# A change to a kernel

A Trainium2 kernel in raw Bass. Each change is traced through the code before it is run; then its result is given, and at the end why.

## The inputs

From the reference program:

~~~python
D_MODEL = 1024
BATCH = 1
SEQ = 1024
DEPTH = 1
DEC_BATCH = 1
DEC_SEQ = 32
PAST_LEN = 1024
CHUNK = 64
N_HEADS = 16
N_KV_HEADS = 4
HEAD_DIM = 64
GROUP = N_HEADS // N_KV_HEADS
WINDOW = 128
N_BACK_CHUNKS = WINDOW // CHUNK
D_ATTN = N_HEADS * HEAD_DIM
D_KV = N_KV_HEADS * HEAD_DIM
D_LRU = D_MODEL
N_LRU_BLOCKS = 16
LRU_BLOCK = D_LRU // N_LRU_BLOCKS
LRU_C = 8.0
LRU_CONV_W = 4
D_FF = 3 * D_MODEL
FFN_CONV_W = 3
N_BRANCH = 2
D_IN = 2 * D_LRU + D_ATTN + 2 * D_KV + N_BRANCH * D_MODEL
IN_SPLITS = [D_LRU, 2 * D_LRU, 2 * D_LRU + D_ATTN, 2 * D_LRU + D_ATTN + D_KV, 2 * D_LRU + D_ATTN + 2 * D_KV]
EPS = 1e-6
NEG = -1e30
kernel_name = "hawk_swa_sink_convffn_stream"
~~~

The reference program's inputs, by name, type and shape:

~~~text
x_prompt: float32 [1, 1024, 1024]
x_sample: float32 [1, 32, 1024]
state_lru_conv: float32 [1, 1, 3, 1024]
state_lru_h: float32 [1, 1, 1024]
cache_k: float32 [1, 1, 128, 4, 64]
cache_v: float32 [1, 1, 128, 4, 64]
state_ffn_conv: float32 [1, 1, 2, 3072]
g_mix: float32 [1, 1024]
w_in: float32 [1, 1024, 5632]
b_gate: float32 [1, 2048]
w_lru_conv: float32 [1, 4, 1024]
b_lru_conv: float32 [1, 1024]
w_lru_a: float32 [1, 16, 64, 64]
b_lru_a: float32 [1, 1024]
w_lru_i: float32 [1, 16, 64, 64]
b_lru_i: float32 [1, 1024]
lru_lambda: float32 [1, 1024]
g_q: float32 [1, 64]
g_k: float32 [1, 64]
attn_sink: float32 [1, 16]
w_br_lru: float32 [1, 1024, 1024]
w_br_attn: float32 [1, 1024, 1024]
w_out: float32 [1, 1024, 1024]
g_ffn: float32 [1, 1024]
w_up: float32 [1, 1024, 6144]
w_ffn_conv: float32 [1, 3, 3072]
b_ffn_conv: float32 [1, 3072]
w_down: float32 [1, 3072, 1024]
~~~

## The kernel

This version passes the check below. Parts that the changes do not touch are left out, as marked.

~~~python
from contextlib import ExitStack
import concourse.bass as bass
import numpy as np
from concourse import mybir
F32 = mybir.dt.float32
F32R = mybir.dt.float32r
ACT = mybir.ActivationFunctionType
ALU = mybir.AluOpType
AXX = mybir.AxisListType.X
P = 128
DM, SEQ, DSEQ, PAD = 1024, 1024, 32, 4
NKV, HD, CHUNK, WIN = 4, 64, 64, 128
DFF = 3 * DM
KT = DM // P
FT = DFF // P
SMP = SEQ + PAD
T = SMP + DSEQ
CHUNKS = [(0, 354), (354, 354), (708, 352)]
NC = SEQ // CHUNK
# ... lines 20 to 22 left out
PAIR_Q1 = 4
PAIR_G = 6
PAIR_B = PAIR_G + KT // 2
# ... lines 26 to 33 left out
def out_before(p):
    return 3 * (p if p <= PAIR_V else p - 1)
# ... lines 36 to 76 left out
def build(nc, xT, W, wab, vecs, mats, kc, vc, yT, o_lconv, o_h, o_fconv, o_kp, o_ks, o_vp, o_vs):
    ctx = ExitStack()
    with ctx:
        def sem(name):
            return ctx.enter_context(nc.semaphore(name))
        base = [(nc.sbuf_base + 63) // 64 * 64]
        end = nc.sbuf_usable_end
        def place(name, shape, dt, at=None):
            size = 4 * int(np.prod(shape[1:]))
            if at is None:
                at = base[0]
# ... lines 88 to 90 left out
        def sb(name, shape, dt=F32, at=None):
            return place(name, shape, dt, at)[0]
        FULL = [P, KT, T]
        x_hi, _ = place("x_hi", FULL, F32R)
        x_lo, _ = place("x_lo", FULL, F32R)
        c_hi, at_c = place("c_hi", FULL, F32R)
        d_lo, at_d = place("d_lo", FULL, F32R)
        act_lo, at_e = place("act_lo", FULL, F32R)
        resid = sb("resid", FULL, F32, at_c)
        sqsum = sb("sqsum", FULL, F32, at_d)
        merged = sb("merged", FULL, F32, at_e)
        act_hi = sb("act_hi", FULL, F32R, at_d)
        irms = resid[:, 7, :]
        def by_token(t):
            return t.rearrange("p r t -> p (r t)").rearrange("p (t r) -> p t r", r=4)
        q_rows = [by_token(sqsum[:, 4:8, :]), by_token(merged[:, 0:4, :])]
        q_sq = [by_token(resid[:, 0:4, :]), by_token(resid[:, 4:8, :])]
# ... lines 108 to 113 stand in the diff
            w_raw.append(r)
            w_lo.append(sb(f"w_lo{s}", [P, DM], F32R, at))
            w_hi.append(sb(f"w_hi{s}", [P, DM], F32R))
        vec = sb("vec", [P, NVEC])
        mat = sb("mat", [P, 3, P])
        ident, ones, bones = mat[:, 0, :], mat[:, 1, :], mat[:, 2, :]
        halfb = sb("halfb", [P, 4 * KT])
        lamc = sb("lamc", [P, 2, KT])
        lam_t = sb("lam_t", [P, 5, KT])
        st_lconv = sb("st_lconv", [P, KT, 2, LRU_HIST])
        st_h = sb("st_h", [P, KT, 2])
        st_fconv = sb("st_fconv", [P, FT, 2, FFN_HIST])
# ... lines 126 to 133 left out
        FA = sb("FA", [P, T])
        FI = sb("FI", [P, T])
        FS = sb("FS", [P, T])
        XC = [sb(f"XC{i}", [P, 354]) for i in range(3)]
        wabs = sb("wabs", [P, 2, P])
        at = [tr]
        def ta(name, shape):
            size = 4 * int(np.prod(shape[1:]))
            t = sb(name, shape, F32, at[0])
            at[0] += (size + 31) // 32 * 32
# ... lines 144 to 155 stand in the diff
        at = [tr]
        GB = ta("GB", [P, FFN_HIST + T])
        GC = [ta(f"GC{i}", [P, 354]) for i in range(3)]
        GV = [ta(f"GV{i}", [P, 354]) for i in range(3)]
        at = [tr]
        nacc = ta("nacc", [P, T])
        nst = ta("nst", [P, 4, 2 * len(NORM_BLOCKS)])
        dg = ta("dg", [P, len(NORM_BLOCKS), P])
        ntmp = [ta(f"ntmp{i}", [P, 354]) for i in range(4)]
        bankpair = [ctx.enter_context(nc.psum_tensor(f"banks{b}", [P, 2, 512], F32)) for b in range(4)]
        bank = [bankpair[b // 2][:, b % 2, :] for b in range(8)]
        XB, YB = bank[0:3], bank[3:6]
        def V(name, i=0, n=1):
            a, _ = VEC[name]
            return vec[:, a + i:a + i + n]
# ... lines 171 to 187 left out
        x_done, y_done = sem("x_done"), sem("y_done")
        x_act, y_act = sem("x_freed_by_act"), sem("y_freed_by_act")
        x_dve, y_dve = sem("x_freed_by_dve"), sem("y_freed_by_dve")
        act_c, dve_c = sem("act_chain"), sem("dve_chain")
        s_eps, s_exp_lam, s_lamc = sem("eps_set"), sem("exp_lambda"), sem("lambda_ready")
# ... lines 193 to 195 left out
        h_ps, h_rt, h_rdy = (sem(f"heads_norm_{x}") for x in ("psum", "root", "ready"))
        a_sink = sem("att_sink_less_top")
        v_done, v_free = sem("v_done"), sem("v_freed")
        a_kc, a_qs, a_qrt, a_S, a_stat, a_exp, a_nrm, a_T, a_ev, a_O, a_hi, a_lo = (
            sem(f"att_{x}") for x in ("cached_k_scaled", "q_sums", "q_roots", "scores", "stats", "exp", "normalised", "transposed",
# ... lines 201 to 207 left out
        s_out = sem("outputs_stored")
        s_own = [sem(f"own_{x}") for x in ("pool", "pe", "act")]
        block = ctx.enter_context(nc.Block())
        NB = NC + 1
        BLOCKS = 2 * NB
        def block_of(g):
            return divmod(g, NB)
        def groups_of(b):
            if b == NC:
                return [(0, P, NC // 2), (P, P, None)]
# ... lines 218 to 224 stand in the diff
            if b == NC:
                return 2 * P - WIN - DSEQ, WIN + DSEQ
            return (0, min(b + 1, 3) * CHUNK) if b % 2 == 0 else ((P, P) if b == 1 else (CHUNK, 3 * CHUNK))
        def columns(b):
            return slice(SMP, T) if b == NC else slice(b * CHUNK, (b + 1) * CHUNK)
        def queries(t, e, b, u):
            t0 = SMP if b == NC else b * CHUNK + u * DSEQ
# ... lines 232 to 249 stand in the diff
                for h in range(2):
                    kk = slice(h * KT // 2, (h + 1) * KT // 2)
                    sp.dma_start(resid[:, kk, c0:c0 + cn], xT[kk, :, c0:c0 + cn].rearrange("k p n -> p k n")).then_inc(s_x[2 * n + h], 16)
                if n == 0:
                    sp.dma_start(mat[:, :, :], mats).then_inc(s_vec, 16)
                    sp.dma_start(vec[:, :], vecs).then_inc(s_vec, 16)
                    sp.dma_start(w_raw[0][:, :], W[0]).then_inc(wx_loaded, 16)
# ... lines 257 to 264 left out
            sp.dma_start(o_lconv, st_lconv[:, :, :, :]).then_inc(s_out, 16)
            sp.dma_start(o_h, st_h[:, :, :]).then_inc(s_out, 16)
            sp.wait_ge(f_lo, 3 * FT)
            sp.dma_start(o_fconv, st_fconv[:, :, :, :]).then_inc(s_out, 16)
            for k in range(KT):
                sp.wait_ge(x_dve if k % 2 == 0 else y_dve, (X_END if k % 2 == 0 else Y_END) - 3 * (KT // 2 - 1 - k // 2))
                sp.dma_start(yT[k], resid[:, k, :]).then_inc(s_out, 16)
            sp.wait_ge(s_out, 16 * (6 + 3 + KT))
        @block.gpsimd
        def _(pool):
# ... lines 275 to 283 left out
            def norm(which):
                for n, (c0, cn) in enumerate(CHUNKS):
                    with pool.Fori(0, 2) as i:
                        for h in range(1, 4):
                            pool.wait_ge(n_hi, i * 4 + (KT * (3 * which + n) + h + 1))
                            pool.sem_inc(s_own[0], 1)
                            nc.gpsimd.tensor_tensor(row(x_lo, i * 4 + h, c0, cn), ntmp[h][:, 0:cn],
                                                    row(x_hi, i * 4 + h, c0, cn).bitcast(F32), ALU.subtract).then_inc(n_lop, 1)
# ... lines 292 to 303 left out
        def _(pe):
            def chunk(s, n, hi, lo, before=None, to=None, ks=range(KT)):
                cc, cn = CHUNKS[n]
                out = bank[3 * s + n if to is None else to]
                for k in ks:
                    if before is not None:
                        before(k)
                    for j, (w, x) in enumerate(((w_hi, hi), (w_hi, lo), (w_lo, hi))):
                        last = nc.tensor.matmul(out[:, 0:cn], w[s][:, k * P:(k + 1) * P], x[:, k, cc:cc + cn],
                                                start=(k == 0 and j == 0), stop=(k == KT - 1 and j == 2))
                if ks[-1] == KT - 1:
                    last.then_inc(x_done if s == 0 else y_done, 1)
            def tile(s, i, p0, hi, lo, free=None, freed=None, before=None, after=None):
                pe.wait_ge(wx_ready if s == 0 else wy_ready, i + (p0 + 1))
                for n, (c0, cn) in enumerate(CHUNKS):
                    if free is not None:
                        pe.wait_ge(free, freed + (n - 2))
                    chunk(s, n, hi, lo, None if before is None else lambda k: before(n, k))
                    if after is not None:
                        after(n)
# ... lines 324 to 327 left out
            def last_row(sem_, value):
                def before(n, k):
                    if k == KT - 1:
                        pe.wait_ge(sem_, value + (n + 1))
                return before
            def norm_sums(which, n):
                pe.wait_ge(n_acc, START + 3 * KT * which + n + 1)
                for b, (_, off) in enumerate(NORM_BLOCKS[3 * n:3 * n + 3]):
                    c0 = CHUNKS[n][0] + off
                    last = nc.tensor.matmul(bank[n][:, 2 * b:2 * b + 2], nacc[:, c0:c0 + P], ones[:, 0:2], start=True, stop=True)
                last.then_inc(n_ps, 1)
            def norm_spread(which, n):
                pe.wait_ge(n_dg, 3 * which + n + 1)
                for b, (_, off) in enumerate(NORM_BLOCKS[3 * n:3 * n + 3]):
                    last = nc.tensor.matmul(bank[6 + n % 2][:, off:off + P], ones, dg[:, 3 * n + b, :], start=True, stop=True)
                last.then_inc(n_bc, 1)
            def normed(which):
                def before(n, k):
                    if (n, k) == ((0, 0) if which else (0, KT // 2)):
                        norm_spread(which, 1)
                    if (n, k) == ((0, KT // 2) if which else (1, 0)):
                        norm_sums(which, 2)
                    if (n, k) == (1, KT // 2):
                        norm_spread(which, 2)
                    if k % 4 == 0:
                        groups = 2 * (3 * which + n) + k // 4 + 1
                        pe.wait_ge(n_lo, START + groups)
                        pe.wait_ge(n_lop, START + 3 * groups)
                return before
            pe.wait_ge(s_vec, 32)
            norm_sums(0, 0)
            norm_spread(0, 0)
            norm_sums(0, 1)
# ... lines 361 to 373 stand in the diff
                for k in range(4 * s, 4 * s + 4):
                    for j, (w, x) in enumerate(((w_hi, x_hi), (w_hi, x_lo), (w_lo, x_hi))):
                        last = nc.tensor.matmul(to[:, 0:2 * P], x[:, k, t0:t0 + P], w[s][:, (k % 4) * 2 * P:(k % 4 + 1) * 2 * P],
                                                start=(k == 0 and j == 0), stop=(k == KT - 1 and j == 2))
# ... lines 378 to 388 stand in the diff
                a, b = block_of(g)
                if g:
                    pe.wait_ge(a_exp, g)
                if b == 0:
                    pe.wait_ge(h_rdy, 3 * a + 3)
                if b == NC:
                    pe.wait_ge(a_kc, 1)
                lo = max(0, b - 2) * CHUNK
                for u in range(units_of(b)):
                    for e in range(2):
                        rows = slice(64 * e, 64 * e + 64)
                        q = queries(q_rows[a], e, b, u)
                        if b == NC:
                            nc.tensor.matmul(bank[4 + e][:, 0:DSEQ], q, kG[a][rows, SMP:T], start=True, stop=True)
                            last = nc.tensor.matmul(bank[4 + e][:, DSEQ:DSEQ + WIN], q, kcs[rows, a, :], start=True, stop=True)
                        else:
                            n = keys_of(b)[1]
                            last = nc.tensor.matmul(bank[4 + e][:, u * 192:u * 192 + n], q, kG[a][rows, lo:lo + n], start=True, stop=True)
                last.then_inc(a_S, 1)
            def transposes(g):
                b = block_of(g)[1]
                pe.wait_ge(a_nrm, g + 1)
                if g:
                    pe.wait_ge(a_ev, g)
                for i, (c0, kn, _) in enumerate(groups_of(b)):
                    for v in range(2 * units_of(b)):
                        last = nc.tensor.transpose(bank[6 + i][0:kn, v * P:v * P + P], pr_of(b)[:, v, c0:c0 + kn], ident)
                last.then_inc(a_T, 1)
            def product(g):
# ... lines 418 to 425 stand in the diff
                for e in range(2):
                    ch = slice(a * P + 64 * e, a * P + 64 * e + 64)
                    for i, (_, kn, m) in enumerate(groups):
                        v = vcs[0:kn, ch] if m is None else vtok[0:kn, m, ch]
                        last = nc.tensor.matmul(bank[3][64 * e:64 * e + 64, 0:n], v, pt[0:kn, i, e * n:e * n + n],
                                                start=(i == 0), stop=(i == len(groups) - 1))
                last.then_inc(a_O, 1)
            def beside(s, p, n, ks):
                if ks[0] == 0:
                    if n == 0:
                        pe.wait_ge(wx_ready if s == 0 else wy_ready, p + 1)
                    if s == 1:
                        pe.wait_ge(x_act, out_before(p) + n + 1)
                    elif p == PAIR_Q1:
# ... lines 440 to 488 stand in the diff
            loop_tiles(PAIR_B + 1, KT // 2 - 1, c_hi, d_lo, c_hi, d_lo, x_dve, X_DVE["B"] + 3, y_dve, Y_DVE["B"] + 3)
            def gated(p0, stage, between=None, second=None, before=None):
                xa, ya, xd = X_ACT[stage], Y_ACT[stage], X_DVE[stage]
                tile(0, 0, p0, x_hi, x_lo, x_act, xa)
                if between is not None:
                    between()
                tile(1, 0, p0, x_hi, x_lo, y_act, ya, before=second)
                pe.wait_ge(x_act, xa + 3)
                if before is not None:
                    pe.wait_ge(r_lo, START + 3 * (KT - 1))
                tile(0, 0, p0 + 1, c_hi, d_lo, before=before)
# ... lines 500 to 505 left out
            def lru_gates(j, n):
# ... lines 507 to 510 left out
                nc.tensor.matmul(bank[7][:, 0:cn], wabs[:, 1, :], XC[n][:, 0:cn], start=True, stop=True).then_inc(r_ps, 1)
# ... lines 512 to 543 left out
            def down(f):
                pe.wait_ge(f_lo, f * (3 * KT) + 3 * (KT - 1))
                pe.wait_ge(x_act, f * UP + (X_ACT["F"] + UP))
                pe.sem_inc(s_own[1], 1)
                with pe.Fori(0, KT // 2) as j:
                    pair = f * PAIRS_PER_PART + j
                    tile(0, pair, PAIR_F + KT, act_hi, act_lo, x_dve, f * DOWN + j * 3 + X_DVE["F"],
                         before=last_row(f_lo, f * (3 * KT) + 3 * (KT - 1)))
# ... lines 552 to 565 left out
        def _(act):
            A = nc.scalar.activation
# ... lines 568 to 570 left out
            def norm_root(which, n):
                act.wait_ge(n_ps, 3 * which + n + 1)
                A(nst[:, 0, 6 * n:6 * n + 6], bank[n][:, 0:6], ACT.Sqrt, bias=epsc[:, 0:1], scale=1.0 / DM).then_inc(n_rt, 1)
            def norm_hi(which, n, i):
                c0, cn = CHUNKS[n]
                for h in range(4):
                    wait(n_f32, i * 4 + (KT * (3 * which + n) + h + 1))
                    A(row(x_hi, i * 4 + h, c0, cn), ntmp[h][:, 0:cn], ACT.Copy).then_inc(n_hi, 1)
            def squares(n):
                c0, cn = CHUNKS[n]
                for h in range(2):
                    kk = slice(h * KT // 2, (h + 1) * KT // 2)
                    act.wait_ge(s_x[2 * n + h], 16)
                    A(merged[:, kk, c0:c0 + cn], resid[:, kk, c0:c0 + cn], ACT.Square).then_inc(n_sq, 1)
# ... lines 585 to 600 left out
            def head_out(s, p, n, to, square, b):
                c0, cn = CHUNKS[n]
                act.wait_ge(x_done if s == 0 else y_done, 3 * p + n + 1)
                A(to[:, c0:c0 + cn], bank[b][:, 0:cn], ACT.Copy)
                A(square[:, c0:c0 + cn], bank[b][:, 0:cn], ACT.Square).then_inc(x_act if s == 0 else y_act, 1)
            def key_root(a, c):
                c0, cn = CHUNKS[c]
                m = 3 * a + c
                act.wait_ge(h_ps, m + 1)
                if m > 2:
                    act.wait_ge(h_rdy, m - 2)
                A(irms[:, c0:c0 + cn], bank[6 + m % 2][:, 0:cn], ACT.Sqrt, bias=epsc[:, 0:1], scale=1.0 / HD).then_inc(h_rt, 1)
            def v_out(tt):
                act.wait_ge(*((v_done, tt + 1) if tt < 6 else (y_done, 3 * PAIR_V + tt - 5)))
# ... lines 615 to 621 stand in the diff
                act.wait_ge(a_stat, g + 1)
                sm, (at, keys), nu = small[g % 2], keys_of(b), 2 * units_of(b)
                for v in range(nu):
                    e, u = (v // 2, v % 2) if nu == 4 else (v, 0)
                    A(pr_of(b)[:, v, at:at + keys], bank[4 + e][:, u * 192:u * 192 + keys], ACT.Exp,
                      bias=sm[:, 1, v:v + 1], scale=rq[:, a, e, 2 * b + u:2 * b + u + 1], accum_out=sm[:, 4, v:v + 1])
                act.wait_ge(a_sink, g + 1)
                A(sm[:, 3, 0:nu], sm[:, 2, 0:nu], ACT.Exp).then_inc(a_exp, 1)
            def att_hi(g):
                a, b = block_of(g)
                cn = DSEQ if b == NC else CHUNK
                act.wait_ge(a_O, g + 1)
                A(c_hi[:, 4 * a:4 * a + 4, columns(b)], bank[3][:, 0:4 * cn].rearrange("p (t r) -> p r t", r=4),
                  ACT.Copy).then_inc(a_hi, 1)
            def gate_out(s, p, n):
                c0, cn = CHUNKS[n]
                j = GATES[2 * (p - PAIR_G) + s]
# ... lines 639 to 686 stand in the diff
                    A(GG[n][:, 0:cn], bank[n][:, 0:cn], ACT.Tanh, bias=halfb[:, half0:half0 + 1], scale=0.5).then_inc(x_act, 1)
            def gates(p0, half0, stage):
                with act.Fori(0, KT - 1) as i:
                    for n, (c0, cn) in enumerate(CHUNKS):
                        wait(y_done, i * 3 + (3 * p0 + n + 1))
                        wait(x_dve, i * 3 + (X_DVE[stage] + n + 1))
                        A(GG[n][:, 0:cn], bank[3 + n][:, 0:cn], ACT.Tanh, bias=halfb[:, bass.ds(i + (half0 + 1), 1)],
                          scale=0.5).then_inc(y_act, 1)
# ... lines 695 to 697 left out
            def lru_u(j):
                for n, (c0, cn) in enumerate(CHUNKS):
                    wait(x_done, j * 3 + (3 * PAIR_R + n + 1))
                    A(U[:, LRU_HIST + c0:LRU_HIST + c0 + cn], bank[n][:, 0:cn], ACT.Copy).then_inc(x_act, 1)
            def lru_x0(j):
                wait(r_fix, j + 1)
                for n, (c0, cn) in enumerate(CHUNKS):
                    A(XC[n][:, 0:cn], U[:, LRU_HIST + c0:LRU_HIST + c0 + cn], ACT.Identity,
                      bias=VD("conv_b", j), scale=VD("conv_w", j * 4 + 3)).then_inc(r_x0, 1)
            def lru_decay(j):
                for n, (c0, cn) in enumerate(CHUNKS):
# ... lines 709 to 711 left out
                    A(FI[:, ck], bank[7][:, 0:cn], ACT.Tanh, bias=halfb[:, cols(j + 3 * KT, 1)], scale=0.5).then_inc(r_tanh, 1)
                    wait(r_tanh, j * 3 + (START + n + 1))
                    A(row(resid, j, c0, cn), FA[:, ck], ACT.Tanh, bias=lamc[:, 0, cols(j, 1)], scale=lamc[:, 0, cols(j, 1)])
                    A(FA[:, ck], FA[:, ck], ACT.Exp, bias=lamc[:, 1, cols(j, 1)], scale=lamc[:, 1, cols(j, 1)]).then_inc(act_c, 1)
                    wait(act_c, j * 3 + (n + 2))
                    A(FS[:, ck], FA[:, ck], ACT.Square).then_inc(r_sqa, 1)
            def lru_root(j):
                act.wait_ge(r_om, j * 3 + 3)
                A(FS[:, :], FS[:, :], ACT.Sqrt, scale=0.25).then_inc(r_root, 1)
            def lru_gelu(j):
                for n, (c0, cn) in enumerate(CHUNKS):
                    wait(y_done, j * 3 + (3 * PAIR_R + n + 1))
                    A(row(sqsum, j, c0, cn), bank[3 + n][:, 0:cn], ACT.Gelu_apprx_tanh).then_inc(y_act, 1)
            def lru_hi(j):
                for n, (c0, cn) in enumerate(CHUNKS):
                    wait(r_z, j * 3 + (n + 1))
                    A(row(c_hi, j, c0, cn), FA[:, c0:c0 + cn], ACT.Copy).then_inc(r_hi, 1)
            load_wab(0)
            act.wait_ge(y_dve, Y_DVE["G0"])
            act.wait_ge(s_out, 16 * 6)
# ... lines 732 to 752 left out
            with act.Fori(0, KT - 1) as k:
                wait(m_mrg, k * 3 + 3)
                A(row(x_hi, k, 0, T), row(merged, k, 0, T), ACT.Copy, scale=0.5).then_inc(m_hi, 1)
            for n, (c0, cn) in enumerate(CHUNKS):
                act.wait_ge(m_mrg, 3 * (KT - 1) + n + 1)
                A(row(x_hi, KT - 1, c0, cn), row(merged, KT - 1, c0, cn), ACT.Copy, scale=0.5).then_inc(m_hi, 1)
            act.wait_ge(y_done, 3 * PAIR_O)
# ... lines 760 to 763 left out
            def h_squares(i, s, n):
                (c0, cn), free, freed = CHUNKS[n], (x_dve, y_dve)[s], (X_DVE, Y_DVE)[s]["O"]
                wait(free, i * 3 + (freed + n + 1))
                A(row(merged, i * 2 + s, c0, cn), row(resid, i * 2 + s, c0, cn), ACT.Square).then_inc(n_sq, 1)
# ... lines 768 to 771 left out
            last = KT // 2 - 1
# ... lines 773 to 806 left out
        def _(dve):
# ... lines 808 to 812 left out
            def norm_scale(which, n):
# ... lines 814 to 820 left out
                for b in range(3):
                    last = D.tensor_scalar(dg[:, 3 * n + b, :], ident, y[:, 2 * b:2 * b + 1], None, ALU.mult)
                last.then_inc(n_dg, 1)
            def norm_rows(which, n, i):
# ... lines 825 to 827 left out
                for h in range(4):
# ... lines 829 to 832 left out
                    D.scalar_tensor_tensor(ntmp[h][:, 0:cn], row(resid, i * 4 + h, c0, cn), VD(g, i * 4 + h),
                                           bank[6 + n % 2][:, 0:cn], ALU.mult, ALU.mult).then_inc(n_f32, 1)
                dve.wait_ge(n_hi, i * 4 + (4 * groups + 1))
                D.tensor_tensor(row(x_lo, i * 4, c0, cn), ntmp[0][:, 0:cn],
                                row(x_hi, i * 4, c0, cn).bitcast(F32), ALU.subtract).then_inc(n_lo, 1)
# ... lines 838 to 843 left out
            D.memset(epsc[:, 1:2], HD * EPS).then_inc(s_eps, 1)
# ... lines 845 to 862 left out
            def key_norm(a, c):
                c0, cn = CHUNKS[c]
                ck = slice(c0, c0 + cn)
                dve.wait_ge(h_rt, 3 * a + c + 1)
                link(D.reciprocal(irms[:, ck], irms[:, ck]))
                link(D.scalar_tensor_tensor(kG[a][:, ck], kG[a][:, ck], V("g_k"), irms[:, ck], ALU.mult, ALU.mult))
                if c == 2:
                    D.tensor_copy(kout[:, a, 0:WIN], kG[a][:, SEQ - WIN:SEQ])
                    link(D.tensor_copy(kout[:, a, WIN:WIN + DSEQ], kG[a][:, SMP:T]))
                D.tensor_scalar(kG[a][:, ck], kG[a][:, ck], V("g_q"), None, ALU.mult).then_inc(h_rdy, 1)
            def query_scale(a):
                dve.wait_ge(a_qrt, a + 1)
# ... lines 875 to 894 left out
            def normalise(g):
# ... lines 896 to 900 left out
                for v in range(nu):
                    last = D.tensor_scalar(pr_of(b)[:, v, at:at + keys], pr_of(b)[:, v, at:at + keys], sm[:, 5, v:v + 1], None, ALU.mult)
                last.then_inc(a_nrm, 1)
            def p_out(g):
# ... lines 905 to 907 left out
                if len(groups) > 1 and groups[1][1] == P:
                    D.tensor_copy(pt[:, :, 0:n], bankpair[3][:, :, 0:n]).then_inc(a_ev, 1)
                else:
                    for i, (_, kn, _) in enumerate(groups):
                        last = D.tensor_copy(pt[0:kn, i, 0:n], bank[6 + i][0:kn, 0:n])
                    last.then_inc(a_ev, 1)
            def att_lo(g):
                a, b = block_of(g)
                cn = DSEQ if b == NC else CHUNK
                here = (slice(None), slice(4 * a, 4 * a + 4), columns(b))
# ... lines 918 to 931 stand in the diff
            for g in range(BLOCKS):
                if g + 1 == NB:
# ... lines 934 to 943 stand in the diff
            link(D.reciprocal(s2, s2))
            link(D.tensor_tensor(s_, e, s2, ALU.mult))
            link(D.tensor_tensor(s2, s_, s_, ALU.mult))
            link(D.memset(ac, 1.0 / 19))
            for m in range(17, 0, -2):
                link(D.tensor_tensor(ac, ac, s2, ALU.mult))
                link(D.tensor_scalar(ac, ac, 1.0 / m, None, ALU.add))
            link(D.tensor_tensor(ac, ac, s_, ALU.mult))
            link(D.tensor_scalar(s2, V("lam", 0, KT), -1.0, 0.0, ALU.mult, ALU.max))
# ... lines 953 to 955 left out
            dve.wait_ge(x_act, out_before(PAIR_B))
            dve.wait_ge(y_act, out_before(PAIR_B))
            with dve.Fori(0, KT // 2) as i:
                for s, (done, free) in enumerate(((x_done, x_dve), (y_done, y_dve))):
                    for n, (c0, cn) in enumerate(CHUNKS):
                        dve.wait_ge(done, i * 3 + (3 * PAIR_B + n + 1))
                        D.scalar_tensor_tensor(row(merged, i * 2 + s, c0, cn), row(merged, i * 2 + s, c0, cn), 1.0,
                                               bank[3 * s + n][:, 0:cn], ALU.add, ALU.mult).then_inc(free, 1)
            dve.wait_ge(s_out, 16 * 6)
            def joins(p0, stage, join):
                ya = Y_ACT[stage]
                dve.wait_ge(x_act, X_ACT[stage] + 3)
                with dve.Fori(0, KT - 1) as j:
                    for n in range(3):
                        dve.wait_ge(y_act, j * 3 + (ya + n - 2))
                        dve.wait_ge(x_done, j * 3 + (3 * p0 + 3 + n + 1))
                        join(j, n, XB, x_dve)
            def last_join(p0, stage, join):
                for n in range(3):
                    dve.wait_ge(y_act, Y_ACT[stage] + 3 * (KT - 2) + n + 1)
                    dve.wait_ge(y_done, 3 * (p0 + KT - 1) + n + 1)
# ... lines 977 to 979 left out
            def lru_history(j):
                dve.wait_ge(x_act, j * 3 + (X_ACT["R"] + 3))
                for r, c0 in enumerate((SEQ, T)):
                    D.tensor_copy(st_lconv[:, cols(j, 1), r, :].rearrange("p a n -> p (a n)"), U[:, c0:c0 + LRU_HIST])
                D.tensor_copy(U[:, SMP:SMP + LRU_HIST], VD("conv0", j * LRU_HIST, LRU_HIST)).then_inc(r_fix, 1)
# ... lines 985 to 1000 left out
            def lru_scan(j):
# ... lines 1002 to 1005 left out
                D.tensor_tensor_scan(FI[:, SMP:T], FA[:, SMP:T], FI[:, SMP:T], VD("h0", j), ALU.mult, ALU.add).then_inc(r_h, 1)
# ... lines 1007 to 1009 left out
                for n, (c0, cn) in enumerate(CHUNKS):
                    dve.wait_ge(y_act, j * 3 + (Y_ACT["R"] + n + 1))
# ... lines 1012 to 1079 left out
            with dve.Fori(0, FFN_PARTS) as f:
                ch.enter(f, 3 * KT)
                with dve.Fori(0, KT) as j:
# ... lines 1083 to 1085 left out
                    dve.wait_ge(x_act, f * UP + j * 3 + (X_ACT["F"] + 3))
                    for r, c0 in enumerate((SEQ, T)):
                        D.tensor_copy(st_fconv[:, bass.ds(ft, 1), r, :].rearrange("p a n -> p (a n)"), GB[:, c0:c0 + FFN_HIST])
                    D.tensor_copy(GB[:, SMP:SMP + FFN_HIST], VD("fconv0", ft * FFN_HIST, FFN_HIST)).then_inc(f_fix, 1)
# ... lines 1090 to 1097 left out
                    for n, (c0, cn) in enumerate(CHUNKS):
                        dve.wait_ge(f_gelu, ft * 3 + (n + 1))
                        dve.wait_ge(y_done, p3 + (3 * PAIR_F + n + 1))
                        D.tensor_tensor(GV[n][:, 0:cn], GC[n][:, 0:cn], bank[3 + n][:, 0:cn], ALU.mult).then_inc(y_dve, 1)
# ... lines 1102 to 1118 left out
def kernel(**inputs):
# ... lines 1120 to 1125 left out
    rows = cat([np.arange(HD) + HD * h for h in order])
    w_in = x["w_in"][0]
    u, y, q, k, v, g0, g1 = np.split(w_in, np.cumsum([DM, DM, DM, NKV * HD, NKV * HD, DM]), axis=1)
    q = _tiles(q[:, rows])
    wv = v
    k, u, y, g0, g1 = (_tiles(w) for w in (k, u, y, g0, g1))
    br_l, br_a = _tiles(x["w_br_lru"][0]), _tiles(x["w_br_attn"][0][rows])
    out = _tiles(x["w_out"][0])
# ... lines 1134 to 1141 stand in the diff
        slots += [u[j], y[j]]
    slots += gated(g0, br_l)
    slots += list(out)
    for f in range(FFN_PARTS):
        for j in range(KT):
            slots += [gate[KT * f + j], up[KT * f + j]]
        slots += list(down[f])
    W = np.stack(slots)
    assert W.shape[0] == NSLOT
    xT = np.zeros((DM, T), f32)
    xT[:, :SEQ], xT[:, SMP:] = x["x_prompt"][0].T, x["x_sample"][0].T
# ... lines 1153 to 1177 left out
    for name, a in (("xT", xT.reshape(KT, P, T)), ("W", W), ("wab", wab), ("vecs", vecs), ("mats", mats), ("kc", kc), ("vc", vc)):
        arrays[name] = ct(a)
        args.append(nc.dram_tensor(name, list(a.shape), F32, kind="ExternalInput").ap())
    outs = dict(yT=[KT, P, T], lconv=[P, KT, 2, LRU_HIST], h=[P, KT, 2], fconv=[P, FT, 2, FFN_HIST],
                kp=[2, P, WIN], ks=[2, P, DSEQ], vp=[WIN, 2 * P], vs=[DSEQ, 2 * P])
    for name, shape in outs.items():
        args.append(nc.dram_tensor("o_" + name, shape, F32, kind="ExternalOutput").ap())
# ... lines 1185 to 1192 left out
    def last(r_):
# ... lines 1194 to 1197 left out
~~~

## The check

Each version is built for the chip and then run in the instruction-level simulator with its race detector on. The run must end, and the outputs must be finite and agree with the reference within bounds. A version can fail by a data race, a semaphore race, a deadlock, NaN or inf, wrong values, a read of memory that it has not written, or a refusal by the build. The simulator fills memory that was never written with NaN and refuses most reads of bytes that still belong to an earlier tile. The race detector takes semaphore waits and drains, with what follows from them, as order. Queue order serves between TensorE's matmuls and transposes, except in the row-tile case below; on another engine it does not order a compute instruction's write after an earlier compute instruction's read, whatever the distance. It also counts as data races, when nothing orders them, two engines on one PSUM bank and 32-partition quadrant, reads included; two matmuls from different row tiles of one tiling mode into one bank and quadrant; and two Pool instructions in which different Q7 cores both read or both write the same 16 partitions, the cores being counted from each operand's start partition. A wait on an engine's compute instruction covers its earlier compute instructions. Most reads of SBUF or PSUM bytes last written under another tensor's name are refused, padding included.

## Change 1, to the kernel above

~~~diff
--- before.py
+++ after.py
@@ -108,6 +108,7 @@
         k_sq = [resid[:, 4, :], resid[:, 5, :]]
         kG = [merged[:, 4, :], merged[:, 7, :]]
         pt = sb("pt", [P, 2, 4 * P], F32, at_e + 6 * T * 4)
+        kout = sb("kout", [P, 2, WIN + DSEQ], F32, at_e + (5 * T * 4 + 31) // 32 * 32)
         w_raw, w_hi, w_lo = [], [], []
         for s in range(2):
             r, at = place(f"w_raw{s}", [P, DM], F32)
@@ -144,12 +145,11 @@
             assert at[0] <= end
             return t
         vtok = ta("vtok", [P, SEQ // P + 1, 2 * P])
-        prA = ta("prA", [P, 4, 3 * CHUNK])
+        prA = ta("prA", [P, 4, 2 * P])
         prB = ta("prB", [P, 4, 2 * P])
         prS = ta("prS", [P, 2, 2 * P])
         kcs = ta("kcs", [P, 2, WIN])
         vcs = ta("vcs", [P, 2 * P])
-        kout = ta("kout", [P, 2, WIN + DSEQ])
         rq = ta("rq", [P, 2, 2, 2 * NC + 2])
         nrq = ta("nrq", [P, 2, 2, 2 * NC + 2])
         small = [ta(f"small{i}", [P, 6, 4]) for i in range(2)]
@@ -218,7 +218,7 @@
             if b < 2:
                 return [(0, CHUNK, 0)] if b == 0 else [(P, P, 0)]
             m = (b - 2) // 2 if b % 2 == 0 else (b - 3) // 2
-            return [(0, P, m), (P, CHUNK if b % 2 == 0 else P, m + 1)]
+            return [(0, P, m), (P, P, m + 1)]
         def pr_of(b):
             return prS if b == NC else (prA, prB)[b % 2]
         def keys_of(b):
@@ -232,18 +232,34 @@
             return t[64 * e:64 * e + 64, t0:t0 + DSEQ, :].rearrange("p t r -> p (t r)")
         def units_of(b):
             return 1 if b == NC else 2
-        A_FILLS = 12
+        SUMS_BANK, SUMS_COL = (6, 3), (0, 2 * P)
         SUMS_AT = {NB - 4: range(0, 6), NB - 3: range(6, 12), NB - 2: range(12, NB)}
-        GATES = [4, 5, 0, 1, 2, 3, 6, 7]
-        G_FILLS = 15
+        GATES = [5, 4, 0, 1, 2, 3, 7, 6]
+        Q1_BLOCKS, GATE_BLOCKS = 12, 21
+        Q1_STEPS = [12] + 7 * [8] + 4 * [7]
+        Q1_TILES, G_TILES = 4, 6
+        assert sum(Q1_STEPS) == 3 * KT * Q1_TILES and Q1_BLOCKS + GATE_BLOCKS == BLOCKS - 1
+        def chunk_of(p0, c):
+            t = c // 3
+            return t % 2, p0 + t // 2, c % 3
         def fill_of(g):
-            if g < A_FILLS:
-                t = g // 3
-                return t % 2, PAIR_Q1 + t // 2, g % 3
-            if NB - 1 <= g < NB - 1 + G_FILLS:
-                t = (g - (NB - 1)) // 3
-                return t % 2, PAIR_G + t // 2, (g - (NB - 1)) % 3
-            return None
+            if g < Q1_BLOCKS:
+                p0, first, n = PAIR_Q1, sum(Q1_STEPS[:g]), Q1_STEPS[g]
+            elif g < BLOCKS - 1:
+                p0, first = PAIR_G, 7 * (g - Q1_BLOCKS)
+                n = min(7, 3 * KT * G_TILES - first)
+            else:
+                p0, first, n = PAIR_G, 3 * KT * G_TILES, KT
+            work = []
+            for i in range(first, first + n):
+                c = chunk_of(p0, i // KT)
+                if not work or work[-1][0] != c:
+                    work.append((c, []))
+                work[-1][1].append(i % KT)
+            return work
+        def filled_in(g):
+            return [c for c, ks in fill_of(g) if ks[-1] == KT - 1]
+        LAST_CHUNKS = [chunk_of(PAIR_G, c) for c in range(3 * G_TILES + 1, 3 * KT)]
         @block.sync
         def _(sp):
             for n, (c0, cn) in enumerate(CHUNKS):
@@ -361,13 +377,15 @@
             def key_sum(a, c):
                 c0, cn = CHUNKS[c]
                 m = 3 * a + c
-                pe.wait_ge(*((x_act, c + 1) if a == 0 else (y_act, out_before(2) + c + 1)))
+                pe.wait_ge((x_act, y_act)[a], c + 1)
                 if m > 1:
                     pe.wait_ge(h_rt, m - 1)
                 nc.tensor.matmul(bank[6 + m % 2][:, 0:cn], bones, k_sq[a][:, c0:c0 + cn], start=True, stop=True).then_inc(h_ps, 1)
-            def first_key_sums(n, k):
-                for c in ((0, 1) if (n, k) == (0, 0) else (2,) if (n, k) == (0, KT // 2) else ()):
-                    key_sum(0, c)
+            def key_sums(a):
+                def before(n, k):
+                    for c in ((0, 1) if (n, k) == (0, 0) else (2,) if (n, k) == (0, KT // 2) else ()):
+                        key_sum(a, c)
+                return before
             def v_half(tt, s):
                 t0 = tt * P if tt < SEQ // P else T - P
                 to = bank[tt % 6]
@@ -378,11 +396,10 @@
                 return last
             def query_sums(a, b):
                 for u in range(units_of(b)):
-                    for e in range(2):
-                        rows = slice(64 * e, 64 * e + 64)
-                        sq = queries(q_sq[a], e, b, u)
-                        at = 2 * (2 * b + u)
-                        last = nc.tensor.matmul(bank[(6, 0)[a] + e][:, at:at + 2], sq, ones[rows, 0:2], start=True, stop=True)
+                    t0 = SMP if b == NC else b * CHUNK + u * DSEQ
+                    sq = q_sq[a][:, t0:t0 + DSEQ, :].rearrange("p t r -> p (t r)")
+                    at = SUMS_COL[a] + 2 * (2 * b + u)
+                    last = nc.tensor.matmul(bank[SUMS_BANK[a]][:, at:at + 2], sq, bones[:, 0:P:HD], start=True, stop=True)
                 if b == NC:
                     last.then_inc(a_qs, 1)
             def scores(g):
@@ -418,8 +435,6 @@
                 a, b = block_of(g)
                 groups = groups_of(b)
                 pe.wait_ge(a_ev, g + 1)
-                if g:
-                    pe.wait_ge(a_lo, g)
                 if b == NC:
                     pe.wait_ge(s_cache, 32)
                 n = units_of(b) * P
@@ -440,49 +455,59 @@
                         pe.wait_ge(v_free, 7 + n)
                     else:
                         pe.wait_ge(y_act, out_before(p) + n - 2)
-                        if (p, n) == (PAIR_G, 0):
-                            pe.wait_ge(a_qrt, 2)
                 chunk(s, n, x_hi, x_lo, to=n, ks=ks)
+            def fill(work):
+                for (s, p, n), ks in work:
+                    beside(s, p, n, ks)
             tile(0, 0, 0, x_hi, x_lo, before=normed(0))
-            tile(1, 0, 0, x_hi, x_lo, before=first_key_sums)
-            for p in (1, 2):
-                tile(0, 0, p, x_hi, x_lo, x_act, out_before(p))
-                tile(1, 0, p, x_hi, x_lo, y_act, out_before(p))
+            tile(1, 0, 0, x_hi, x_lo, before=key_sums(0))
+            tile(0, 0, 1, x_hi, x_lo, x_act, out_before(1), before=key_sums(1))
+            tile(1, 0, 1, x_hi, x_lo, y_act, out_before(1))
+            tile(0, 0, 2, x_hi, x_lo, x_act, out_before(2))
+            tile(1, 0, 2, x_hi, x_lo, y_act, out_before(2))
             pe.wait_ge(wx_ready, PAIR_V + 1)
             for tt in range(6):
                 pe.wait_ge(*((x_act, out_before(2) + tt + 1) if tt < 3 else (y_act, out_before(2) + tt - 2)))
                 v_half(tt, 0)
             pe.wait_ge(wy_ready, PAIR_V + 1)
-            for tt in range(6):
+            for tt in range(3):
                 v_half(tt, 1).then_inc(v_done, 1)
-                if tt < 3:
-                    key_sum(1, tt)
+            pe.wait_ge(h_rt, 6)
             for tt in range(6, 9):
                 pe.wait_ge(v_free, tt - 5)
                 v_half(tt, 0).then_inc(x_done, 1)
-            for tt in range(6, 9):
-                v_half(tt, 1).then_inc(y_done, 1)
-            pe.wait_ge(h_rt, 6)
-            for b in range(NB):
-                query_sums(0, b)
+                for b in SUMS_AT[tt - 6 + NB - 4]:
+                    query_sums(0, b)
+            for tt in range(3, 6):
+                v_half(tt, 1).then_inc(v_done, 1)
+            v_half(6, 1).then_inc(y_done, 1)
             pe.wait_ge(v_free, 6)
             scores(0)
-            for g in range(BLOCKS):
-                work = fill_of(g)
+            for tt in range(7, 9):
+                v_half(tt, 1).then_inc(y_done, 1)
+            (s, p, n), ks = fill_of(0)[0]
+            beside(s, p, n, ks[:6])
+            scores(1)
+            transposes(0)
+            beside(s, p, n, ks[6:])
+            fill(fill_of(0)[1:])
+            for g in range(1, BLOCKS):
                 if g + 1 < BLOCKS:
                     scores(g + 1)
-                transposes(g)
-                if work is not None:
-                    beside(*work, range(0, KT))
+                if g > 1:
+                    pe.wait_ge(a_lo, g - 1)
                 if g in SUMS_AT:
                     pe.wait_ge(x_act, out_before(PAIR_G))
                     pe.wait_ge(y_act, out_before(PAIR_G))
                     for b in SUMS_AT[g]:
                         query_sums(1, b)
-                product(g)
-            for s, p in ((1, PAIR_B - 2), (0, PAIR_B - 1), (1, PAIR_B - 1)):
-                for n in range(3):
-                    beside(s, p, n, range(KT))
+                product(g - 1)
+                transposes(g)
+                fill(fill_of(g))
+            pe.wait_ge(a_lo, BLOCKS - 1)
+            product(BLOCKS - 1)
+            for s, p, n in LAST_CHUNKS:
+                beside(s, p, n, range(KT))
             pe.wait_ge(a_lo, BLOCKS)
             tile(0, 0, PAIR_B, c_hi, d_lo, y_act, out_before(PAIR_B))
             tile(1, 0, PAIR_B, c_hi, d_lo)
@@ -615,7 +640,7 @@
                 A(vtok[:, tt, :], bank[tt % 6][:, 0:2 * P], ACT.Copy).then_inc(v_free, 1)
             def query_root(a):
                 act.wait_ge(a_qs, a + 1)
-                sums = bankpair[(3, 0)[a]][:, :, 0:4 * NC + 2].rearrange("p e (b n) -> p e b n", n=2)[:, :, :, 0]
+                sums = bank[SUMS_BANK[a]][:, SUMS_COL[a]:SUMS_COL[a] + 4 * NC + 2].rearrange("p (u e) -> p e u", e=2)
                 A(rq[:, a, :, 0:2 * NC + 1], sums, ACT.Sqrt, bias=epsc[:, 1:2]).then_inc(a_qrt, 1)
             def exps(g):
                 a, b = block_of(g)
@@ -639,48 +664,56 @@
                 act.wait_ge(x_done if s == 0 else y_done, 3 * p + n + 1)
                 A(merged[:, j, c0:c0 + cn], bank[n][:, 0:cn], ACT.Tanh, bias=halfb[:, KT + j:KT + j + 1],
                   scale=0.5).then_inc(x_act if s == 0 else y_act, 1)
-            for n in range(3):
-                head_out(0, 0, n, kG[0], k_sq[0], n)
-            for c in range(3):
-                key_root(0, c)
-            for s, p, r_ in ((1, 0, 0), (0, 1, 1), (1, 1, 2), (0, 2, 3)):
+            for a, s in ((0, 0), (1, 1)):
                 for n in range(3):
-                    head_out(s, p, n, q_rows[0][:, :, r_], q_sq[0][:, :, r_], 3 * s + n)
-            for n in range(3):
-                head_out(1, 2, n, kG[1], k_sq[1], 3 + n)
-            for tt in range(9):
+                    head_out(s, 0, n, kG[a], k_sq[a], 3 * s + n)
+                for c in range(3):
+                    key_root(a, c)
+            for p in (1, 2):
+                for s in range(2):
+                    for n in range(3):
+                        r_ = 2 * (p - 1) + s
+                        head_out(s, p, n, q_rows[0][:, :, r_], q_sq[0][:, :, r_], 3 * s + n)
+            for tt in range(6):
                 v_out(tt)
-                if 0 < tt < 4:
-                    key_root(1, tt - 1)
-            act.wait_ge(v_free, 9)
-            act.dma_start(o_vp, vtok[:, SEQ // P - 1, :]).then_inc(s_out, 16)
-            act.dma_start(o_vs, vtok[P - DSEQ:P, SEQ // P, :]).then_inc(s_out, 16)
+            query_root(0)
             act.wait_ge(h_rdy, 6)
-            for a in range(2):
-                act.dma_start(o_kp[a], kout[:, a, 0:WIN]).then_inc(s_out, 16)
-                act.dma_start(o_ks[a], kout[:, a, WIN:WIN + DSEQ]).then_inc(s_out, 16)
-            query_root(0)
-            A(lam_t[:, 0, :], V("lam", 0, KT), ACT.Abs).then_inc(act_c, 1)
-            act.wait_ge(act_c, 1)
-            A(lam_t[:, 1, :], lam_t[:, 0, :], ACT.Exp, scale=-1.0).then_inc(s_exp_lam, 1)
             exps(0)
-            for g in range(BLOCKS):
-                if g + 1 < BLOCKS:
-                    exps(g + 1)
-                work = fill_of(g)
-                if work is not None:
-                    s, p, n = work
+            for tt in range(6, 9):
+                v_out(tt)
+            def fill_out(chunks):
+                for s, p, n in chunks:
                     if p < PAIR_G:
                         r_ = 2 * (p - PAIR_Q1) + s
                         head_out(s, p, n, q_rows[1][:, :, r_], q_sq[1][:, :, r_], n)
                     else:
+                        if (s, p, n) == (0, PAIR_G, 0):
+                            act.wait_ge(s_out, 16 * 6)
                         gate_out(s, p, n)
-                att_hi(g)
-                if g + 2 == NB:
+            for g in range(BLOCKS):
+                if g:
+                    fill_out(filled_in(g - 1))
+                if g > 1 and g == NB - 2:
+                    act.wait_ge(a_O, g)
                     query_root(1)
-            for s, p in ((1, PAIR_B - 2), (0, PAIR_B - 1), (1, PAIR_B - 1)):
-                for n in range(3):
-                    gate_out(s, p, n)
+                if g:
+                    att_hi(g - 1)
+                if g + 1 < BLOCKS:
+                    exps(g + 1)
+                if g == 2:
+                    act.wait_ge(v_free, 9)
+                    act.dma_start(o_vp, vtok[:, SEQ // P - 1, :]).then_inc(s_out, 16)
+                    act.dma_start(o_vs, vtok[P - DSEQ:P, SEQ // P, :]).then_inc(s_out, 16)
+                if g == 5:
+                    for a in range(2):
+                        act.dma_start(o_kp[a], kout[:, a, 0:WIN]).then_inc(s_out, 16)
+                        act.dma_start(o_ks[a], kout[:, a, WIN:WIN + DSEQ]).then_inc(s_out, 16)
+            fill_out(filled_in(BLOCKS - 1))
+            att_hi(BLOCKS - 1)
+            A(lam_t[:, 0, :], V("lam", 0, KT), ACT.Abs).then_inc(act_c, 1)
+            act.wait_ge(act_c, 1)
+            A(lam_t[:, 1, :], lam_t[:, 0, :], ACT.Exp, scale=-1.0).then_inc(s_exp_lam, 1)
+            fill_out(LAST_CHUNKS)
             def first_gate(p0, half0):
                 for n, (c0, cn) in enumerate(CHUNKS):
                     act.wait_ge(x_done, 3 * p0 + n + 1)
@@ -918,14 +951,14 @@
                 dve.wait_ge(a_hi, g + 1)
                 D.tensor_tensor(d_lo[here], bank[3][:, 0:4 * cn].rearrange("p (t r) -> p r t", r=4), c_hi[here].bitcast(F32),
                                 ALU.subtract).then_inc(a_lo, 1)
-            for c in range(3):
-                key_norm(0, c)
+            D.memset(prA[:, :, 3 * CHUNK:2 * P], 0.0)
             D.memset(prB[:, :, 0:CHUNK], 0.0)
             D.memset(prS[:, :, 0:2 * P - WIN - DSEQ], 0.0)
+            for a in range(2):
+                for c in range(3):
+                    key_norm(a, c)
             dve.wait_ge(s_cache, 32)
             D.tensor_scalar(kcs[:, :, :], kcs[:, :, :], V("g_q"), None, ALU.mult).then_inc(a_kc, 1)
-            for c in range(3):
-                key_norm(1, c)
             query_scale(0)
             stats(0)
             normalise(0)
@@ -934,10 +967,12 @@
                     query_scale(1)
                 if g + 1 < BLOCKS:
                     stats(g + 1)
+                if g:
+                    att_lo(g - 1)
                 p_out(g)
                 if g + 1 < BLOCKS:
                     normalise(g + 1)
-                att_lo(g)
+            att_lo(BLOCKS - 1)
             dve.wait_ge(s_exp_lam, 1)
             e, s_, s2, ac = (lam_t[:, i, :] for i in (1, 2, 3, 4))
             link(D.tensor_scalar(s2, e, 2.0, None, ALU.add))
@@ -1134,8 +1169,8 @@
     gate, up = (_tiles(w) for w in np.split(x["w_up"][0], 2, axis=1))
     down = [_tiles(w) for w in np.split(x["w_down"][0], FFN_PARTS, axis=0)]
     slots = []
-    slots += [k[0], *q[0:4], k[1], *(wv.reshape(KT, P, 2 * P).transpose(1, 0, 2).reshape(P, 2, -1).transpose(1, 0, 2)), *q[4:8]]
-    slots += [*(g1[j] for j in (4, 5, 0, 1, 2, 3, 6, 7)), *br_a]
+    slots += [k[0], k[1], *q[0:4], *(wv.reshape(KT, P, 2 * P).transpose(1, 0, 2).reshape(P, 2, -1).transpose(1, 0, 2)), *q[4:8]]
+    slots += [*(g1[j] for j in (5, 4, 0, 1, 2, 3, 7, 6)), *br_a]
     def gated(g, b):
         return [g[0], g[1]] + [w for j in range(KT - 2) for w in (b[j], g[j + 2])] + [b[KT - 2], b[KT - 1]]
     for j in range(KT):
~~~

### Trace

1. The hunks in order.
   - `kout` moves from the `ta` arena to row 5 of `merged`.
   - `prA` grows from 192 to 256 columns.
   - `groups_of` gives 128 keys in the second group for even blocks.
   - Fill tables (`Q1_STEPS`, `GATES`, `fill_of`) and the sums places (banks 6 and 3) are new.
   - `key_sum` and `key_sums(a)`: head 1's sums move into tile(0,0,1).
   - `query_sums`: K becomes 128, with `bones[:, 0:P:HD]`.
   - `product` and `beside` lose waits; the PE main loop is skewed by one block.
   - `query_root` reads one bank; the ACT order is rewritten.
   - DVE: a `prA` memset is added, and all three memsets go ahead of `key_norm`; `att_lo` is delayed by one block.
   - Host slots: `k[1]` and the `g1` order change.

2. `kout`: a row is 1060·4 = 4240 bytes. The start is 21200 rounded up to 21216, the length is 2·160·4 = 1280, and the end is 22496. `pt` starts at 25440, and `kG` holds rows 4 and 7. Can gate j=5, the first in `GATES`, overwrite it too soon? `act.wait_ge(s_out, 16 * 6)` stands before that gate and covers all six stores. Arena space falls by 1280−1024 bytes. Closed.

3. Gates over the queries: `q_rows[1]` is rows 0 to 3 of `merged`, four elements per token. Does a gate overwrite tokens not yet scored?
   - Chunk 7 (row 0, n=1) ends at unit 63, so at g = 12+9 = 21. It reaches token 176, block 2, while scores(22) is already issued.
   - Chunk 13 (row 2, n=1) ends at unit 111, g = 27. It reaches token 706, block 11; scores(28) is exactly block 11 of the second half and precedes the fill.
   - Chunk 17 ends at unit 143, g = 32, token 1059; scores(33) is block 16.
   - Row 4 (`kG[0]`) is first written after unit 31, g = 16, with scores(16) issued at g = 15. Rows 7 and 6 come after scores(33) and product(33).

   Matmuls complete in program order, as the Trainium skill's TensorE page states, so `x_done` and `y_done` cover the scores. Closed.

4. Sums: a `[128,128]` stationary operand with two `bones` columns gives both heads' sums in columns 0 and 1, and `"p (u e) -> p e u"` matches. Bank 6 is free after `pe.wait_ge(h_rt, 6)`. In bank 3, columns 256 onward, PE has waited `a_lo` ≥ g−1. query_root(1) follows `a_O` ≥ 15; product(15) waits `a_lo` 15, which needs att_lo(14), then att_hi(14), which stands after query_root on ACT. No PE, ACT or DVE overlap remains.

5. Key sums: key_sum(1,0) waits `y_act` 1, from head_out(1,0,0), which ACT reaches after key_root(0,2). That needs `h_ps` 3, issued in tile(1,0,0) at k=4. No cycle.

6. Skewed loop: PE at trip g does scores(g+1) (`a_exp` g+1 from exps(g), ACT trip g−1), product(g−1) (`a_lo` g−1, and `a_ev` g from p_out(g−1)), then transposes(g) (`a_nrm` g+1 from DVE trip g−1). At g=1, g=16 and g=33 each producer is in an earlier trip or precedes it. Start: exps(0) needs scores(0), which needs `v_free` 6, already given by v_out(0..5). v_half(6..8) need `v_free` 1 to 3, and v_out(0..2) need only the three early `v_done`. No deadlock.
   - Does p_out(g) overwrite `pt` under product(g−1)? att_lo(g−1) precedes it on DVE and waits `a_hi`, hence `a_O`. That closes.

7. Wider groups: even blocks transpose `prA` columns 128..255, of which 192..255 are the new zeros. b=14 has m=6 and reads `vtok` tiles 6 and 7, both written. Values hold.

8. The memsets now open the attention part of DVE. Which bytes do they share? `at = [tr]` starts both the attention arena and the norm arena.
   - Attention: `vtok` is 9·256·4 = 9216 bytes, so `prA` is tr+9216 to 13312 and `prB` is 13312 to 17408.
   - Norm: `nacc` takes 4240, padded to 4256; `nst`, at 18 columns from three blocks a chunk, 288; `dg` 4608. `ntmp0` then starts at 9152, and each ntmp takes 1416 padded to 1440: `ntmp1` at 10592, `ntmp2` at 12032, `ntmp3` at 13472 to 14912.
   - `prA[:, 1, 192:256]` is 11008 to 11264, inside `ntmp1`. `prA[:, 2..3, 192:]` lies in `ntmp2`. `prB[:, 1, 0:64]` is 14336 to 14592, inside `ntmp3`.

9. Who still reads `ntmp1..3`? Pool's `norm`: `tensor_tensor(row(x_lo, ...), ntmp[h][:, 0:cn], ...)` for h=1,2,3, incrementing `n_lop`; and ACT's `norm_hi`, `A(row(x_hi, ...), ntmp[h]...)`, incrementing `n_hi`. On chunk 2, i=1, DVE's last printed wait is `n_hi` ≥ i·4 + 4·groups + 1, which covers ACT's read of `ntmp[0]` only. DVE then subtracts `ntmp[0]` and the norm ends.
   - Pool's subtraction of `ntmp[1]` starts only after its own `n_hi` wait for h=1, which comes after the one DVE waited for.

10. Was that order supplied before? The old text ran key_norm(0,0..2) first, with `dve.wait_ge(h_rt, 3 * a + c + 1)`. `h_rt` 3 follows key_sum(0,2), which PE issues after `normed` has waited `n_lop` for every group of three chunks. So the old memsets followed all reads of `ntmp`. The new memsets precede `key_norm` and have no wait of their own.
    - Could an earlier DVE wait supply it? Lines 829-832 and 845-862 are left out. The ring reuse inside `norm_rows` would wait for an earlier group's `n_lop`, not the final one. No printed line orders the last group's Pool reads before the memsets.

11. Does this also damage data? Pool could subtract zeros in part of `x_lo` rows 5 to 7, and ACT could copy zeros into `x_hi`. The detector names the unordered write first. No printed line orders the DVE memset over `ntmp0` (9984 to 10240) after DVE's own read either; queue order alone would not do, since the check does not accept it for a write after a read.

12. Weighing: the skewed loop, the gate rows and the bank sharing all close. The moved memsets write norm scratch that Pool and ACT may still be reading, and the wait that ordered them now comes after. That is met early, on nearly any schedule. Only an unseen wait at the end of the norm could close it, so the forecast is a data race.

Verdict before the run: it fails with a data race (chance of passing: 17 in 100).

### Result

The version read memory that it had not written, or went out of bounds.

~~~text
RuntimeError: Attempt to read data for sbuf tensor ntmp2_110 (id: 67) accessed memory that's potentially conflicting with
  - prA_89 (line 90, 
~~~

## Trying a fix

Steps 8 to 10 found this: the message's reader is of `ntmp2`, and the conflicting owner `prA_89` took its bytes with the moved memset. The name list is cut after `prA_89`. The repair restores `h_rt` ahead of all three memsets, with no new wait.

~~~diff
--- before.py
+++ after.py
@@ -952,10 +952,11 @@
                 D.tensor_tensor(d_lo[here], bank[3][:, 0:4 * cn].rearrange("p (t r) -> p r t", r=4), c_hi[here].bitcast(F32),
                                 ALU.subtract).then_inc(a_lo, 1)
+            for c in range(3):
+                key_norm(0, c)
             D.memset(prA[:, :, 3 * CHUNK:2 * P], 0.0)
             D.memset(prB[:, :, 0:CHUNK], 0.0)
             D.memset(prS[:, :, 0:2 * P - WIN - DSEQ], 0.0)
-            for a in range(2):
-                for c in range(3):
-                    key_norm(a, c)
+            for c in range(3):
+                key_norm(1, c)
             dve.wait_ge(s_cache, 32)
             D.tensor_scalar(kcs[:, :, :], kcs[:, :, :], V("g_q"), None, ALU.mult).then_inc(a_kc, 1)
~~~

The memsets now follow `h_rt` 3. That comes after the key sums, which PE issues once `normed` has waited for the last `n_lo` and `n_lop`, so every read of `ntmp` is ordered before them. They still precede `normalise(0)`, whose `a_nrm` covers them for the transposes. No count or size changes. The remaining risk is a second fault in the skewed loop or at the new place of `kout`, hidden by this early stop. Chance of passing: 77 in 100.

The patched version passed the check.

The patched version passed, which confirms that the memsets were the only fault the check meets; it was not run on a chip. It cures the fault: the writes now follow a wait that covers every `ntmp` read. It gives up only the memsets' place ahead of head 0's `key_norm`. The other hunks were run only together. "restores" and "moved" are true of `prB` and `prS` only; the `prA` memset is new in the change.

## Why change 1 failed

The deciding rule is in the check: most reads of SBUF or PSUM bytes last written under another tensor's name are refused. DVE's last printed norm wait on `n_hi` covers `ntmp[0]` only, so ACT's `norm_hi` or Pool's subtraction for h = 2 can still be due when the memset lands. Parts of DVE's norm code are left out (lines 829 to 832, 838 to 843 and 845 to 862 among them), so that no wait there covers those reads is inferred; the refusal and the passing patch bear it out. Before the change, the `prB` and `prS` memsets stood behind `key_norm(0, c)`, and `prA` had none.

On a chip, not run, the same unwaited write could zero live norm data: the Trainium skill's architecture page says engines run in parallel, ordered only through semaphores.

The trace in hindsight. Steps 8 to 10 reached the cause, but step 11 chose the wrong outcome: "The detector names the unordered write first." Nothing checked that. The same step described Pool and ACT reading the zeros, which is the kind of read that was refused, and still filed it as a race. The cut message does not say which of the two engines read. Step 12 carried the choice into the forecast.

Step 8 also missed `prB` row 0, columns 0 to 63: it is 13312 to 13568, so it meets the end of `ntmp2` up to 13448 and `ntmp3` from 13472. Step 1 calls `GATES` and `fill_of` new; both stood in the kernel before and are rewritten. The write over `ntmp0` noted in step 11 remains in the patched version but is ordered there, since the same chain passes through PE's `n_lo` wait.

To carry over. When a change adds or moves a tile's first write so that it stands ahead of a wait, and the tile shares its bytes with an earlier phase's scratch, check that every engine's last reads of that scratch are still waited for, the writer's own included. If the write can land before such a read, expect the refusal of a foreign read as well as a race.
